# A change to a kernel

A Trainium2 kernel in raw Bass. Each change is traced through the code before it is run; then its result is given, and at the end why.

## The inputs

From the reference program:

~~~python
D_MODEL = 1024
BATCH = 1
SEQ = 512
DEPTH = 1
D_MIX = D_MODEL
DA_HEADS = 4
DA_HEAD_DIM = 64
DA_VAL_DIM = 2 * DA_HEAD_DIM
DA_QK = DA_HEADS * 2 * DA_HEAD_DIM
DA_WIDTH = DA_HEADS * DA_VAL_DIM
ML_HEADS = 4
ML_HEAD_DIM = (D_MIX - DA_WIDTH) // ML_HEADS
ML_WIDTH = ML_HEADS * ML_HEAD_DIM
ML_CONV = 4
ML_CHUNK = 64
IN_SPLITS = (DA_QK, DA_QK, DA_WIDTH, ML_WIDTH, ML_WIDTH, ML_WIDTH, ML_WIDTH, ML_HEADS, ML_HEADS)
N_IN = sum(IN_SPLITS)
MEM_LEN = 256
X_HEADS = 4
X_HEAD_DIM = D_MODEL // X_HEADS
N_GROUPS = 4
EXPERTS_PER_GROUP = 8
N_EXPERTS = N_GROUPS * EXPERTS_PER_GROUP
TOP_K = 2
D_EXPERT = 512
MOE_BLOCK = 128
Q_BLOCK = 128
ROPE_THETA = 10000.0
EPS = 1e-6
DEPTH_2 = 2
D_CONV = 512
CONV_WIDTH = 31
N_HEADS = 8
D_HEAD_OUT = 64
D_ATTN = N_HEADS * D_HEAD_OUT
D_MIX_2 = D_CONV + D_ATTN
Q_LORA = 256
KV_LORA = 128
N_IDX_HEADS = 8
D_IDX = 64
TOPK_MAX = 256
N_BUCKETS = 32
MAX_DISTANCE = 128
D_IN_PROJ = sum(SPLIT_SIZES)
_drawn_inputs = setup_inputs
def setup_inputs(seed=0):
    out = dict(first_inputs(seed))
    for name, value in second_inputs(seed + 1).items():
        if name != "x":
            out[name + "_2"] = value
    return out
def setup_inputs(seed=0):
    import zlib
    import numpy as np
    out = dict(_drawn_inputs(seed))
    spreads = {}
    factors = {'ml_conv_b': 3.072,
     'ml_norm_g': 3.132,
     'norm_x_g': 4.985,
     'norm_mem_g': 5.74,
     'b_router_group': 11.576,
     'b_router_expert': 5.286,
     'conv_b_2': 3.305,
     'conv_ln_b_2': 4.816,
     'q_norm_g_2': 3.356}
    for name, (base, spread) in spreads.items():
        noise = np.random.default_rng([zlib.crc32(name.encode()), seed]).standard_normal(out[name].shape)
        drawn = base * np.exp(spread * noise) if base else spread * noise
        out[name] = jnp.asarray(drawn.astype(out[name].dtype))
    for name, factor in factors.items():
        out[name] = (out[name] * factor).astype(out[name].dtype)
    return out
~~~

## The kernel

This version passes the check below. Parts that the changes do not touch are left out, as marked.

~~~python
import math
from contextlib import ExitStack
import numpy as np
import concourse.bass as bass
from concourse import mybir
F32 = mybir.dt.float32
U32 = mybir.dt.uint32
ALU = mybir.AluOpType
ACT = mybir.ActivationFunctionType
AX = mybir.AxisListType
T = 512
D = 1024
# ... lines 13 to 23 left out
    at, n = {}, 0
    for name, w in fields:
        at[name] = (n, w)
# ... lines 27 to 46 left out
        self.at = {}
        self.plan = None
    def step(self, *name):
        self.value += self.by
        if name:
            assert name not in self.at, name
            self.at[name] = self.value
        return self.sem, self.by
    def done(self, *name):
        return self.sem, (1 if self.plan is None else self.plan[name])
# ... lines 57 to 59 left out
        self.plan, self.at, self.value = self.at, {}, 0
# ... lines 61 to 64 left out
    def wait_ge(self, sem, value):
        if self.seen.get(sem.name, 0) < value:
            self.seen[sem.name] = value
            self.e.wait_ge(sem, value)
# ... lines 69 to 92 left out
    def at(self, *name):
        return self.views[self.of[name]]
class Ring:
# ... lines 96 to 117 left out
    def at(self, name, *shape):
        return self.views[self.slot[name]](*shape)
    def landed(self, name):
        return self.counts[self.slot[name]].done(*name)
# ... lines 122 to 131 left out
def build(nc, a, out):
    with ExitStack() as ctx:
# ... lines 134 to 171 left out
        k.banks = Banks([ctx.enter_context(nc.psum_tensor(f"bank{i}", [128, 512], F32))[:, :] for i in range(8)])
# ... lines 173 to 179 left out
        def P(name, lo=0, hi=None):
            at, w = P_AT[name]
            return prm[:, at + lo:at + (w if hi is None else hi)]
        k.C, k.P = C, P
# ... lines 184 to 188 left out
        k.HT = view(ht_at, 8, 512)
# ... lines 190 to 220 left out
def memory(k, view, small, base, ht_at):
# ... lines 222 to 262 left out
    k.QX = view(base + 4096, 8, 512)
    k.px = [view(base + 12288 + j * 256, 256) for j in range(8)]
    k.PX = [view(base + 14336 + j * 1024, 2, 512) for j in range(2)]
    k.gacc = view(base + 18164, 512)
# ... lines 267 to 274 left out
    k.f_ss = small(4)
    at = [base]
# ... lines 277 to 298 left out
    at[0] = base + 17140
# ... lines 300 to 302 left out
    at[0] = base + 18164
# ... lines 304 to 372 left out
def sp_first(k, sp):
    P, R = k.pe, k.ring
# ... lines 375 to 389 left out
    R.ends[Y_SLOT] = [(P, ("yT", 7))]
    R.ends[GATE_SLOT] = [(P, ("mlo", 3, 1))]
# ... lines 392 to 401 left out
    def w_xq_part(n):
        R.load(sp, ("w_xq", n), rows(k.a["w_xq"], 8, 1024)[:, :, n * 512:(n + 1) * 512], (8, 512), P, ("qx", 4 * n + 3))
# ... lines 404 to 414 left out
    R.ends[tokens] = [(P, ("xs", 7))]
    R.ends[cross] = [(P, ("xv", 3, 1))]
    R.ends[features] = [(P, ("lg", 1))]
    R.ends[router] = [(P, ("slot",)), (k.h3_out[0], ("h3", 2)), (k.h3_out[1], ("h3", 3))]
# ... lines 419 to 460 left out
def pe_gate(k, pe, l, n, among=range(8)):
    b = k.banks.take(pe, k.dve, "gc", l, n, among=among)
    pe.wait_ge(*k.dve.done("ada", l, 2, n))
    product(pe, b, [(k.C("ones"), k.gacc)]).then_inc(*k.pe.step("gc", l, n))
def pe_by_feature(k, pe, name, count, w, f, src, among=range(8)):
    b = k.banks.take(pe, count, *name, among=among)
    product(pe, b, [(w[:, c, f * 128:(f + 1) * 128], src[:, c, :]) for c in range(8)]).then_inc(*k.pe.step(*name))
def pe_by_token(k, pe, name, count, w, t, among=range(8)):
    b = k.banks.take(pe, count, *name, among=among)
    product(pe, b, [(k.HT[:, c, t * 128:(t + 1) * 128], w[:, c, :]) for c in range(8)]).then_inc(*k.pe.step(*name))
def pe_mixer_in(k, pe):
    P, A, V, B, R = k.pe, k.act, k.dve, k.banks, k.ring
    pe.wait_ge(*A.done("hT", "mix", 6))
    pe.wait_ge(*V.done("hT", "mix", 7))
    for g in range(8):
        w = R.at(("w_in", g // 4), 8, 512)
        pe.wait_ge(*R.landed(("w_in", g // 4)))
        pe_by_feature(k, pe, ("qk", g), A, w, g % 4, k.HT)
# ... lines 479 to 484 left out
    pe.wait_ge(*R.landed(("w_in", 2)))
# ... lines 486 to 495 left out
def pe_among(k, pe, what, i):
    P, A, V, R = k.pe, k.act, k.dve, k.ring
    if what == "gates":
        b = k.banks.take(pe, V, "gates", among=AMONG_BANKS)
        pe.wait_ge(*k.gw_in.done("gates"))
        for c in range(8):
            for m in range(2):
                ins = product(pe, b[32 * m:32 * m + 4, :], [(k.GW[:, c, 4 * m:4 * m + 4], k.HT[:, c, :])], c == 0, c == 7)
        ins.then_inc(*P.step("gates"))
    elif what == "mqk":
        pe.wait_ge(*R.landed(("w_in", 3 + i // 4)))
        pe_by_feature(k, pe, ("mqk", i), A, R.at(("w_in", 3 + i // 4), 8, 512), i % 4, k.HT, AMONG_BANKS)
    else:
        pe.wait_ge(*R.landed(("w_in", 5)))
        pe_by_token(k, pe, ("mv", i), A if i % 2 else V, R.at(("w_in", 5), 8, 512), i, AMONG_BANKS)
def pe_diff_attention(k, pe):
    P, A, V, B = k.pe, k.act, k.dve, k.banks
    pe.wait_ge(*V.done("rot", 7))
    for tick in range(2 * 15 + 7):
# ... lines 515 to 536 left out
        if tick in AMONG:
# ... lines 538 to 547 left out
def pe_mlstm(k, pe):
    P, A, V, B, R = k.pe, k.act, k.dve, k.banks, k.ring
    pe.wait_ge(*k.c2_in.done("consts"))
    for tick in range(2 * 3 + 3):
        for h, phase in live(tick, 4, 2, 2):
# ... lines 553 to 555 left out
            elif phase == 2:
# ... lines 557 to 561 left out
                pe.wait_ge(*R.landed(("w_in", 6)))
# ... lines 563 to 565 left out
                for u in range(2):
                    b = B.take(pe, V, "mlo", h, u)
                    pe.wait_ge(*V.done("mls", h, 3))
                    for t in (2 * u, 2 * u + 1):
                        i = product(pe, b[:, 129 * (t % 2):129 * (t % 2) + 129],
                                    [(k.pt[:, s, t * 128:(t + 1) * 128], k.MV[:, s, h, :]) for s in range(t + 1)])
                    i.then_inc(*P.step("mlo", h, u))
def pe_mem(k, pe):
    P, A, V, B, R = k.pe, k.act, k.dve, k.banks, k.ring
    pe_features(k, pe, "mem", k.M, 2)
    pe.wait_ge(*A.done("hT", "mem", 6))
    pe.wait_ge(*V.done("hT", "mem", 7))
    for n in range(2):
        w = R.at(("w_xk", n), 8, 512)
        pe.wait_ge(*R.landed(("w_xk", n)))
        for f in range(2):
            b = B.take(pe, A, "kx", n, f)
            for g in range(2):
                lo = (2 * f + g) * 128
                i = product(pe, b[:, g * 256:(g + 1) * 256], [(w[:, c, lo:lo + 128], k.memT[:, c, :]) for c in range(8)])
            i.then_inc(*P.step("kx", n, f))
    for n in range(2):
        w = R.at(("w_xv", n), 8, 512)
        pe.wait_ge(*R.landed(("w_xv", n)))
        for t in range(2):
            b = B.take(pe, A, "vx", n, t)
            product(pe, b, [(k.memT[:, c, t * 128:(t + 1) * 128], w[:, c, :]) for c in range(8)]).then_inc(*P.step("vx", n, t))
def pe_out(k, pe, name, src, tiles=[(t, n) for t in range(4) for n in range(2)]):
    B, R = k.banks, k.ring
    ws = [R.at((name, j), 4, 1024) for j in range(2)]
    for j in range(2):
        pe.wait_ge(*R.landed((name, j)))
    for t, n in tiles:
        b = B.take(pe, k.dve, "o", name, t, n, among=ROUTER_BANKS)
        product(pe, b, [(src[:, c, t * 128:(t + 1) * 128], ws[c // 4][:, c % 4, n * 512:(n + 1) * 512])
                        for c in range(8)]).then_inc(*k.pe.step("o", name, t, n))
def pe_cross(k, pe):
    P, A, V, B, R = k.pe, k.act, k.dve, k.banks, k.ring
    pe_features(k, pe, "x", k.XNx, 4)
    b = B.take(pe, V, "u")
# ... lines 606 to 622 stand in the diff
                                [(k.QX[:, 2 * h + c, t * 128:(t + 1) * 128], k.KX[:, 2 * h + c, :]) for c in range(2)])
                i.then_inc(*P.step("xs", s))
            elif phase == 3:
                b = B.take(pe, A, "xt", s)
                pe.wait_ge(*V.done("xp", s))
                for m in range(2):
                    for u in range(2):
                        i = pe.e.transpose(b[:, (m * 2 + u) * 128:(m * 2 + u + 1) * 128],
                                           k.px[(2 * s + u) % 8][:, m * 128:(m + 1) * 128], k.ident)
                i.then_inc(*P.step("xt", s))
            elif phase == 5 and v == 1:
                for c in range(2):
                    b = B.take(pe, A if c else V, "xv", h, c)
                    pe.wait_ge(*A.done("xt", s))
# ... lines 637 to 643 stand in the diff
def pe_router_turn(k, pe, t):
    for q in range(2):
        b = k.banks.take(pe, k.dve if q else k.act, "tr", t, q, among=ROUTER_BANKS)
        pe.wait_ge(*k.dve.done("xn", "f", t))
        for f in range(4):
            i = pe.e.transpose(b[:, f * 128:(f + 1) * 128],
                               k.XNf[t % 2].rearrange("p (q k) -> p k q", k=8)[:, 4 * q + f, :], k.ident)
        i.then_inc(*k.pe.step("tr", t, q))
def pe_router_logits(k, pe, u):
    w = k.WR
    pe.wait_ge(*k.wr_in.done("w"))
    b = k.banks.take(pe, k.act, "lg", u, among=ROUTER_BANKS)
    for t in (2 * u, 2 * u + 1):
        pe.wait_ge(*k.act.done("tr", t, 0))
        pe.wait_ge(*k.dve.done("tr", t, 1))
    product(pe, b[0:40, 0:256], [(w[:, c, :], k.HT[:, c, u * 256:u * 256 + 256]) for c in range(8)]).then_inc(*k.pe.step("lg", u))
def pe_router_tokens(k, pe, u):
    b = k.banks.take(pe, k.dve, "lt", u, among=ROUTER_BANKS)
    pe.wait_ge(*k.act.done("lg", u))
    for t in range(2):
        i = pe.e.transpose(b[:, t * 40:t * 40 + 40], k.LR[0:40, u, t * 128:t * 128 + 128], k.ident[0:40, 0:40])
    i.then_inc(*k.pe.step("lt", u))
def pe_router_ranks(k, pe, u):
    b = k.banks.take(pe, k.dve, "rk", u, among=ROUTER_BANKS)
    pe.wait_ge(*k.dve.done("as", u))
    own = (k.C("before"), k.AS[:, 2 * u:2 * u + 2, :].rearrange("p t e -> p (t e)"))
    earlier = (k.C("ones"), k.ASP[:, 2 * u:2 * u + 2, :].rearrange("p t e -> p (t e)"))
    product(pe, b[:, 0:64], [own], True, False)
    pe.wait_ge(*k.dve.done("asp", 2 * u))
    product(pe, b[:, 0:64], [earlier], False, True).then_inc(*k.pe.step("rk", u))
def pe_router_slots(k, pe, u):
    b = k.banks.at("slot") if u else k.banks.take(pe, k.dve, "slot", among=(7,))
    pe.wait_ge(*k.dve.done("ohs", u))
    pairs = [(k.OHS[:, q, :], k.AHV[:, q, :]) for q in range(4 * u, 4 * u + 4)]
    i = product(pe, b[:, 0:32], pairs, u == 0, u == 1)
    if u:
        i.then_inc(*k.pe.step("slot"))
def pe_router(k, pe):
# ... lines 682 to 687 stand in the diff
    pe_out(k, pe, "w_xo", k.OT, [(2, 1), (3, 0)])
    pe_router_turn(k, pe, 2)
    pe_out(k, pe, "w_xo", k.OT, [(3, 1)])
    pe_router_logits(k, pe, 0)
    pe_router_tokens(k, pe, 0)
    pe_router_turn(k, pe, 3)
    pe_router_logits(k, pe, 1)
    pe_router_tokens(k, pe, 1)
    pe_router_ranks(k, pe, 0)
    pe_router_slots(k, pe, 0)
    pe_router_ranks(k, pe, 1)
    pe_router_slots(k, pe, 1)
    b = B.take(pe, V, "cnt", among=(7,))
    pe.wait_ge(*V.done("asp", 3))
    product(pe, b[:, 0:32], [(k.C("ones"), k.ASP[:, 4, :])]).then_inc(*P.step("cnt"))
def pe_expert_rows(k, pe, e):
    b = k.banks.take(pe, k.dve, "xT", e)
    xg = k.xg[e % 2][0:BLK, :].rearrange("p (q k) -> p k q", k=8)
    pe.wait_ge(*k.xg_in[e % 2].done(e))
    for c in range(8):
        i = pe.e.transpose(b[:, c * BLK:(c + 1) * BLK], xg[:, c, :], k.ident[0:BLK, 0:BLK])
    i.then_inc(*k.pe.step("xT", e))
def pe_expert_up(k, pe, e):
    P, V, B, R = k.pe, k.dve, k.banks, k.ring
    j = e % 2
    w1, w3 = R.at(("w1", e), 8, 512), R.at(("w3", e), 8, 512)
    b = B.take(pe, V, "up", e)
    pe.wait_ge(*R.landed(("w1", e)))
    pe.wait_ge(*R.landed(("w3", e)))
    pe.wait_ge(*V.done("xT", e))
    for c in range(8):
        product(pe, b[0:BLK, :], [(k.xt[j][:, c, :], w1[:, c, :])], c == 0, c == 7)
        i = product(pe, b[64:128, :], [(k.xt[j][:, c, :], w3[:, c, :])], c == 0, c == 7)
    i.then_inc(*P.step("up", e))
def pe_expert_gated(k, pe, e):
    b = k.banks.take(pe, k.dve, "gT", e)
    hs = k.hs[e % 2][0:BLK, :].rearrange("p (q k) -> p k q", k=4)
    pe.wait_ge(*k.dve.done("up", e))
    for c in range(4):
        i = pe.e.transpose(b[:, c * BLK:(c + 1) * BLK], hs[:, c, :], k.ident[0:BLK, 0:BLK])
    i.then_inc(*k.pe.step("gT", e))
def pe_expert_down(k, pe, e):
    P, A, V, B, R = k.pe, k.act, k.dve, k.banks, k.ring
    w2 = R.at(("w2", e), 4, 1024)
    b = B.take(pe, A, "dn", e)
    pe.wait_ge(*R.landed(("w2", e)))
# ... lines 734 to 768 left out
def act_features(k, act, tag, nt, dst, scale, bias=None):
    for f in range(0, 8, 2):
        act.wait_ge(*k.pe.done("hT", tag, f))
        act.e.activation(dst[:, f, 0:nt * 128], k.banks.at("hT", tag, f)[:, 0:nt * 128], ACT.Identity,
                         scale=scale[:, f:f + 1],
# ... lines 774 to 777 left out
def act_mixer_in(k, act):
    P, A, V, B = k.pe, k.act, k.dve, k.banks
    for g in range(8):
# ... lines 781 to 783 left out
        act.e.activation(k.raw[g % 2], B.at("qk", g), ACT.Copy,
                         scale=0.125 if g < 4 else 1.0).then_inc(*A.step("qk", g))
# ... lines 786 to 799 left out
def act_diff_attention(k, act):
    P, A, V, B = k.pe, k.act, k.dve, k.banks
    for tick in range(2 * 15 + 5):
# ... lines 803 to 820 left out
        if tick == GATE_AT["softplus"]:
            act.wait_ge(*V.done("abs f"))
            act.e.activation(g0, g0, ACT.Exp, scale=-1.0).then_inc(*A.step())
            act.wait_ge(*A.last())
            act.e.activation(g0, g0, ACT.Ln, bias=1.0).then_inc(*A.step("softplus"))
        if tick == GATE_AT["exp"]:
            act.wait_ge(*V.done("g3"))
            act.e.activation(g3, g3, ACT.Exp, scale=-1.0).then_inc(*A.step("g3"))
# ... lines 829 to 833 left out
    P, A, V, B = k.pe, k.act, k.dve, k.banks
    act.wait_ge(*V.done("gs"))
    for tick in range(2 * 3 + 2):
        for h, phase in live(tick, 4, 2, 1):
            NB, NBM = k.nb[h % 2][:, 0:512], k.nb[h % 2][:, 512:1024]
            if phase == 0:
                act_copy(k, act, NB, B.at("mlb", h), "mlb", h)
                if h:
                    act_mo(k, act, h - 1)
            else:
                act.wait_ge(*V.done("nbm", h))
                for s in range(4):
                    lo = s * 128
                    bias = k.GS[:, s * 4 + h:s * 4 + h + 1]
                    if h:
                        act.wait_ge(*V.done("mls", h - 1, s))
                    if s < 3:
                        act.e.activation(k.wt[s][:, lo + 128:512], NB[:, lo + 128:512], ACT.Exp, bias=bias)
                    act.e.activation(k.wt[s][:, lo:lo + 128], NBM[:, lo:lo + 128], ACT.Exp,
                                     bias=bias).then_inc(*A.step("wt", h, s))
    act_mem_squares(k, act)
    act_mo(k, act, 3)
def act_mo(k, act, t):
    act_copy(k, act, k.MO[:, t, :], k.banks.at("mo", t), "mo", t)
def act_mem_squares(k, act):
    act.wait_ge(*k.m_in.done("mem"))
    for t in range(2):
        act.wait_ge(*k.act.last())
        act.e.activation(k.mj, k.M[:, t, :], ACT.Square, accum_out=k.m_ss[:, t:t + 1]).then_inc(*k.act.step("sq", "mem", t))
def act_mem(k, act):
    P, A, B = k.pe, k.act, k.banks
    act_features(k, act, "mem", 2, k.memT, k.P("gmem"))
    for n in range(2):
        for f in range(2):
            c = 4 * n + 2 * f
            act_copy(k, act, k.KX[:, c:c + 2, :], B.at("kx", n, f).rearrange("p (g m) -> p g m", g=2), "kx", n, f)
        for t in (2 * n, 2 * n + 1):
            act.wait_ge(*A.done("mo", t))
            act.e.activation(k.MO[:, t, :], k.MO[:, t, :], ACT.Sigmoid).then_inc(*A.step("mo gate", t))
    for n in range(2):
        for t in range(2):
            act_copy(k, act, k.VX[:, t, n * 512:(n + 1) * 512], B.at("vx", n, t), "vx", n, t)
def act_squares(k, act, junk, ss, tag, after, t):
    act.wait_ge(*k.dve.done(*after, t, 1))
# ... lines 878 to 883 stand in the diff
        act_squares(k, act, k.junkx, k.xx_ss, "x", ("o", "w_out"), t)
# ... lines 885 to 893 stand in the diff
            xs = k.XS[:, s % 8, :]
            if phase == 0:
                act.wait_ge(*V.done("xs", s))
                for u in range(2):
                    if s >= 4:
                        act.wait_ge(*P.done("xt", s - 4))
                    i = act.e.activation(k.px[(2 * s + u) % 8], B.at("xs", s)[:, 256 * u:256 * u + 256], ACT.Exp,
                                         bias=xs[:, u:u + 1], accum_out=xs[:, 2 + u:3 + u])
                i.then_inc(*A.step("xs", s))
            elif phase == 3:
                if h >= 2:
                    act.wait_ge(*P.done("xv", h - 2, 1))
                act_copy(k, act, k.PX[h % 2][:, :, v * 256:v * 256 + 256], B.at("xt", s).rearrange("p (m q) -> p m q", m=2),
# ... lines 907 to 912 stand in the diff
    act.wait_ge(*k.dve.done("xn", "f", t))
    act.e.dma_start(k.h3_d[t * 128:(t + 1) * 128, :], k.XNf[t % 2]).then_inc(*k.h3_out[t % 2].step("h3", t))
def act_router_turn(k, act, t):
    act_row_store(k, act, t)
    act_copy(k, act, k.HT[:, 0:4, t * 128:(t + 1) * 128], k.banks.at("tr", t, 0).rearrange("p (f s) -> p f s", f=4), "tr", t, 0)
def act_router_logits(k, act, u):
    act.wait_ge(*k.act.done("sq", "f", 3))
    act_copy(k, act, k.LR[0:40, u, :], k.banks.at("lg", u)[0:40, 0:256], "lg", u)
def act_router(k, act):
    P, A, V, B = k.pe, k.act, k.dve, k.banks
    for t in range(4):
        act.wait_ge(*V.done("o", "w_xo", t, 1))
        if t:
            act.wait_ge(*A.done("sq", "f", t - 1))
        act.e.activation(k.junkf, k.X[:, t, :], ACT.Square, accum_out=k.f_ss[:, t:t + 1]).then_inc(*A.step("sq", "f", t))
        if t:
            act_router_turn(k, act, t - 1)
    act_router_logits(k, act, 0)
    act_router_turn(k, act, 3)
    act_router_logits(k, act, 1)
    act.wait_ge(*V.done("tab"))
    act.e.dma_start(k.tab_d.rearrange("(p c) o -> p (c o)", p=128), k.TAB).then_inc(*k.tab.step("clear"))
def act_first(k, act):
    P, A, V, a = k.pe, k.act, k.dve, k.a
    c_first = C_AT["cos"][0]
    act.e.dma_start(k.cst[:, 0:c_first], a["consts"][:, 0:c_first]).then_inc(*k.c_in.step("consts"))
    act.e.dma_start(k.prm, a["params"]).then_inc(*k.c_in.step("params"))
    for t in range(4):
        act.wait_ge(*k.x_in[t].done("x"))
        if t:
            act.wait_ge(*A.last())
        act.e.activation(k.junk0, k.X[:, t, :], ACT.Square, accum_out=k.x_ss[:, t:t + 1]).then_inc(*A.step("sq", "mix", t))
    act.wait_ge(*k.c_in.done("params"))
    act.e.activation(k.CACT, k.P("c"), ACT.Silu).then_inc(*A.step("cact"))
    act.e.dma_start(k.cst[:, c_first:], a["consts"][:, c_first:]).then_inc(*k.c2_in.step("consts"))
    act_features(k, act, "mix", 4, k.HT, k.P("gmix"))
    act_mixer_in(k, act)
    act_diff_attention(k, act)
    act_mlstm(k, act)
    act_mem(k, act)
# ... lines 953 to 970 left out
def dve_features(k, dve, tag, nt, dst, scale, bias=None):
    for f in range(1, 8, 2):
        d, s = dst[:, f, 0:nt * 128], k.banks.at("hT", tag, f)[:, 0:nt * 128]
        dve.wait_ge(*k.pe.done("hT", tag, f))
        if bias is None:
            i = dve.e.tensor_scalar(d, s, scale[:, f:f + 1], None, ALU.mult)
        else:
            i = dve.e.tensor_scalar(d, s, scale[:, f:f + 1], bias[:, f:f + 1], ALU.mult, ALU.add)
# ... lines 979 to 985 left out
def dve_ada(k, dve, l, part, n, acc):
    w = k.ring.at(("ada", l, part, n), 8, 512)
    dve.wait_ge(*k.ring.landed(("ada", l, part, n)))
    dve.wait_ge(*k.act.done("cact"))
    dve.e.tensor_scalar(acc, w[:, 0, :], k.CACT[:, 0:1], None, ALU.mult).then_inc(*k.dve.step())
    for c in range(1, 8):
        dve.wait_ge(*k.dve.last())
        dve.e.scalar_tensor_tensor(out=acc, in0=w[:, c, :], scalar=k.CACT[:, c:c + 1], in1=acc, op0=ALU.mult,
                                   op1=ALU.add).then_inc(*(k.dve.step("ada", l, part, n) if c == 7 else k.dve.step()))
def dve_mod(k, dve, l, part):
# ... lines 996 to 1000 left out
    else:
# ... lines 1002 to 1005 left out
        dve.e.tensor_tensor(dst, dst, k.P(f"gpre{l}"), ALU.mult).then_inc(*V.step("scale", l))
def dve_mods(k, dve, i):
    l, part, n = MODS[i]
    dve_ada(k, dve, l, part, n, k.macc[:, n * 512:(n + 1) * 512])
def dve_mixer_in(k, dve):
    P, A, V, B, C = k.pe, k.act, k.dve, k.banks, k.C
# ... lines 1012 to 1044 left out
    P, V = k.pe, k.dve
# ... lines 1046 to 1055 left out
    P, A, V = k.pe, k.act, k.dve
# ... lines 1057 to 1086 left out
    P, A, V, B, C = k.pe, k.act, k.dve, k.banks, k.C
    for tick in range(2 * 15 + 7):
# ... lines 1089 to 1127 left out
    P, A, V, B, C = k.pe, k.act, k.dve, k.banks, k.C
    em = k.GS[:, 16:32].rearrange("p (t h) -> p t h", t=4)
    for tick in range(2 * 3 + 3):
# ... lines 1131 to 1170 left out
    P, A, V, G = k.pe, k.act, k.dve, k.pool
# ... lines 1172 to 1211 left out
        dve.wait_ge(*k.pe.done("o", name, t, n))
        dve.e.tensor_tensor(x, x, k.banks.at("o", name, t, n), ALU.add).then_inc(*k.dve.step("o", name, t, n))
def dve_residual(k, dve, name, tag, ss, put, between):
    for t in range(4):
        dve_add_out(k, dve, name, t)
        dve_mean_square(k, dve, ss[:, t:t + 1], D, tag, t)
        if t:
            put(k, dve, t - 1)
        between(k, dve, t)
    put(k, dve, 3)
def dve_mods_between(k, dve, t):
    if t == 0:
        dve_mods(k, dve, 5)
    elif t == 1:
        dve_mod(k, dve, 1, 0)
        dve_mods(k, dve, 6)
    elif t == 2:
        dve_mods(k, dve, 7)
def dve_put_x(k, dve, t):
    dve.wait_ge(*k.pool.done("root", "x", t))
    dve.e.tensor_scalar(k.XNx[:, t, :], k.X[:, t, :], k.xx_ss[:, t:t + 1], None, ALU.mult).then_inc(*k.dve.step("xn", "x", t))
def dve_put_f(k, dve, t):
    dve.wait_ge(*k.pool.done("root", "f", t))
    dve.wait_ge(*k.gain_in.done("ffn"))
    if t >= 2:
        dve.wait_ge(*k.pe.done("tr", t - 2, 1))
        dve.wait_ge(*k.h3_out[t % 2].done("h3", t - 2))
    dve.e.scalar_tensor_tensor(out=k.XNf[t % 2], in0=k.X[:, t, :], scalar=k.f_ss[:, t:t + 1], in1=k.gain, op0=ALU.mult,
                               op1=ALU.mult).then_inc(*k.dve.step("xn", "f", t))
def dve_gate(k, dve, l, n):
    V = k.dve
    dve.wait_ge(*k.pe.done("gc", l, n))
    dve.wait_ge(*k.bg_in.done("post", l, n))
    dve.e.tensor_tensor(k.BG, k.BG, k.banks.at("gc", l, n), ALU.add).then_inc(*V.step("gc", l, n))
    dve.wait_ge(*V.last())
    dve.e.tensor_tensor(k.GG[l][:, n * 512:(n + 1) * 512], k.BG, k.BP, ALU.mult).then_inc(*V.step("gg", l, n))
def dve_cross(k, dve):
    P, A, V, B = k.pe, k.act, k.dve, k.banks
    dve_features(k, dve, "x", 4, k.HT, k.P("gx"))
    dve_copy(k, dve, k.BG[0:8, 0:384], B.at("u")[0:8, 0:384], "u")
# ... lines 1252 to 1259 stand in the diff
            xs = k.XS[:, s % 8, :]
            if phase == 0:
                dve.wait_ge(*P.done("xs", s))
                dve.e.tensor_reduce(xs[:, 0:2], B.at("xs", s).rearrange("p (u m) -> p u m", u=2), AX.X, ALU.max,
                                    negate=True).then_inc(*V.step("xs", s))
            elif phase == 1:
                dve.wait_ge(*A.done("xs", s))
                dve.e.reciprocal(xs[:, 4:6], xs[:, 2:4]).then_inc(*V.step("xr", s))
            elif phase == 2:
                dve.wait_ge(*V.done("xr", s))
                for u in range(2):
                    p = k.px[(2 * s + u) % 8]
                    i = dve.e.tensor_scalar(p, p, xs[:, 4 + u:5 + u], None, ALU.mult)
# ... lines 1273 to 1280 stand in the diff
    V, C = k.dve, k.C
    def then(i, *name):
        i.then_inc(*V.step(*name))
        dve.wait_ge(*V.last())
    tiles = (2 * u, 2 * u + 1)
    two = slice(2 * u, 2 * u + 2)
    LG, GM, GI, EL, EM, EI = k.LG, k.GM, k.GI, k.EL, k.EM, k.EI
    dve.wait_ge(*k.pe.done("lt", u))
    then(dve.e.tensor_tensor(LG[:, two, :], k.banks.at("lt", u)[:, 0:80].rearrange("p (t g) -> p t g", t=2),
                             k.P("brout").unsqueeze(1).broadcast_to([128, 2, 40]), ALU.add), "lt", u)
    for t in tiles:
        then(dve.e.max(GM[:, t, :], LG[:, t, 0:8]))
        then(dve.e.max_index(GI[:, t, :], GM[:, t, :], LG[:, t, 0:8]))
    then(dve.e.tensor_copy(k.gif[:, two], GI[:, two, 0]))
    then(dve.e.tensor_tensor(k.OHG[:, two, :], C("iota", 0, 4).unsqueeze(1).broadcast_to([128, 2, 4]),
                             k.gif[:, two].unsqueeze(2).broadcast_to([128, 2, 4]), ALU.is_equal))
    if between:
        between()
    for t in tiles:
        then(dve.e.tensor_tensor(k.ELT[:, t, :].rearrange("p (g e) -> p g e", g=4),
                                 LG[:, t, 8:40].rearrange("p (g e) -> p g e", g=4),
                                 k.OHG[:, t, :].unsqueeze(2).broadcast_to([128, 4, 8]), ALU.mult))
    then(dve.e.tensor_reduce(EL[:, two, :], k.ELT[:, two, :].rearrange("p t (g e) -> p t e g", g=4), AX.X, ALU.add))
    for t in tiles:
        then(dve.e.max(EM[:, t, :], EL[:, t, :]))
        then(dve.e.max_index(EI[:, t, :], EM[:, t, :], EL[:, t, :]))
    EID = k.EID[:, two, :]
    then(dve.e.tensor_copy(EID, EI[:, two, 0:2]))
    then(dve.e.scalar_tensor_tensor(out=EID, in0=k.gif[:, two].unsqueeze(2).broadcast_to([128, 2, 2]), scalar=8.0, in1=EID,
                                    op0=ALU.mult, op1=ALU.add))
    AH = k.AH[:, 4 * u:4 * u + 4, :]
    then(dve.e.tensor_tensor(AH, C("iota", 0, 32).unsqueeze(1).broadcast_to([128, 4, 32]),
                             EID.rearrange("p t j -> p (t j)").unsqueeze(2).broadcast_to([128, 4, 32]), ALU.is_equal))
    AJ = AH.rearrange("p (t j) e -> p j t e", t=2)
    then(dve.e.tensor_tensor(k.AS[:, two, :], AJ[:, 0], AJ[:, 1], ALU.add), "as", u)
    if u == 0:
        dve.e.memset(k.ASP[:, 0, :], 0.0).then_inc(*V.step())
        dve.e.tensor_copy(k.ASP[:, 1, :], k.AS[:, 0, :]).then_inc(*V.step("asp", 0))
    else:
        then(dve.e.tensor_tensor(k.ASP[:, 3, :], k.ASP[:, 2, :], k.AS[:, 2, :], ALU.add), "asp", 2)
    dve.wait_ge(*V.last())
    dve.e.tensor_tensor(k.ASP[:, 2 * u + 2, :], k.ASP[:, 2 * u + 1, :], k.AS[:, 2 * u + 1, :], ALU.add).then_inc(*V.step("asp", 2 * u + 1))
    i = dve.e.tensor_tensor(k.AHV[:, 4 * u:4 * u + 4, :], AH,
                            C("slotm", 4 * u, 4 * u + 4).unsqueeze(2).broadcast_to([128, 4, 32]), ALU.mult)
    i.then_inc(*V.step("ahv", u))
def dve_router_place(k, dve, u):
    V, C = k.dve, k.C
    four = slice(4 * u, 4 * u + 4)
    rank = k.banks.at("rk", u)[:, 0:64].rearrange("p (t e) -> p t e", t=2).unsqueeze(2).broadcast_to([128, 2, 2, 32])
    dve.wait_ge(*k.pe.done("rk", u))
    dve.e.tensor_tensor(k.PP[:, four, :].rearrange("p (t j) e -> p t j e", t=2), rank,
                        k.AH[:, four, :].rearrange("p (t j) e -> p t j e", t=2), ALU.mult).then_inc(*V.step("rk", u))
    dve.wait_ge(*V.last())
    dve.e.tensor_reduce(k.RK[:, four], k.PP[:, four, :], AX.X, ALU.add).then_inc(*V.step())
    dve.wait_ge(*V.last())
    dve.e.tensor_tensor(k.OHS[:, four, :], C("iota").unsqueeze(1).broadcast_to([128, 4, 128]),
                        k.RK[:, four].unsqueeze(2).broadcast_to([128, 4, 128]), ALU.is_equal).then_inc(*V.step("ohs", u))
def dve_router(k, dve):
    P, A, V, B, C = k.pe, k.act, k.dve, k.banks, k.C
    def then(i, *name):
        i.then_inc(*V.step(*name))
        dve.wait_ge(*V.last())
    for t in range(4):
        dve_add_out(k, dve, "w_xo", t)
        dve_mean_square(k, dve, k.f_ss[:, t:t + 1], D, "f", t)
        if t == 2:
            dve_gate(k, dve, 1, 1)
# ... lines 1348 to 1353 stand in the diff
    dve_router_pick(k, dve, 1)
    dve_router_place(k, dve, 1)
    b = B.at("slot")
    dve.wait_ge(*P.done("slot"))
    then(dve.e.tensor_scalar(k.IDA[0:64, :], b[0:64, 0:32], -float(T), -float(T), ALU.is_ge, ALU.mult))
    dve.e.scalar_tensor_tensor(out=k.IDX[0:64, :], in0=b[0:64, 0:32], scalar=2.0 * T, in1=k.IDA[0:64, :], op0=ALU.add,
                               op1=ALU.add).then_inc(*V.step("idx"))
    dve.e.tensor_scalar(k.IDY, b[:, 0:32], 2.0, C("high2"), ALU.mult, ALU.add).then_inc(*V.step("slot"))
def dve_router_weights(k, dve, part):
    P, A, V, B, C = k.pe, k.act, k.dve, k.banks, k.C
    def then(i, *name):
        i.then_inc(*V.step(*name))
        dve.wait_ge(*V.last())
    if part == 0:
        dve.e.tensor_tensor(k.GE, k.LG[:, :, 0:4], k.GM[:, :, 0:1].broadcast_to([128, 4, 4]), ALU.subtract).then_inc(*V.step("ge"))
        dve.e.tensor_tensor(k.ex, k.EM[:, :, 1], k.EM[:, :, 0], ALU.subtract).then_inc(*V.step("ex"))
        dve.e.tensor_copy(k.CN, B.at("cnt")[:, 0:32]).then_inc(*V.step("cnt"))
    elif part == 1:
        eid8 = k.EID.rearrange("p t j -> p (t j)")
        then(dve.e.scalar_tensor_tensor(out=k.DST, in0=eid8, scalar=float(CAP), in1=k.RK, op0=ALU.mult, op1=ALU.add))
        then(dve.e.tensor_copy(k.DSTU, k.DST))
        then(dve.e.tensor_copy(k.SIDU, C("slotid")), "dst")
    elif part == 2:
        dve.wait_ge(*A.done("ex"))
        then(dve.e.tensor_reduce(k.gw, k.GE, AX.X, ALU.add))
        then(dve.e.reciprocal(k.gw, k.gw))
        then(dve.e.tensor_scalar(k.dn4, k.ex, 1.0, None, ALU.add))
        then(dve.e.reciprocal(k.dn4, k.dn4))
        then(dve.e.tensor_tensor(k.W12[:, 0, :], k.gw, k.dn4, ALU.mult))
        then(dve.e.tensor_tensor(k.W12[:, 1, :], k.W12[:, 0, :], k.ex, ALU.mult))
def dve_router_extra(k, dve, part):
    V, C = k.dve, k.C
    def then(i, *name):
        i.then_inc(*V.step(*name))
        dve.wait_ge(*V.last())
    CN, NB, XC, CU = k.CN, k.NB, k.XC, k.CU
    turns = C("iota", 0, NX)
    xe, xb = k.xe[:, 0:NX], k.xb[:, 0:NX]
    if part == 0:
        then(dve.e.tensor_scalar(NB, CN, float(BLK), None, ALU.is_gt))
        for lim in range(2 * BLK, CAP, BLK):
# ... lines 1395 to 1415 left out
    P, V, B = k.pe, k.dve, k.banks
# ... lines 1417 to 1425 left out
    P, V, B = k.pe, k.dve, k.banks
# ... lines 1427 to 1430 left out
def dve_first(k, dve):
    P, A, V, G = k.pe, k.act, k.dve, k.pool
# ... lines 1433 to 1436 left out
    dve_features(k, dve, "mix", 4, k.HT, k.P("gmix"))
# ... lines 1438 to 1462 left out
        i = dve.e.tensor_scalar(k.DG[:, q, :], k.ident, k.W12[:, j, t:t + 1], None, ALU.mult)
    i.then_inc(*V.step("dg"))
def pool_root(k, pool, ss, *name):
    pool.wait_ge(*k.dve.done("ms", *name))
    pool.e.tensor_tensor(ss, ss, k.C("half").broadcast_to([128, ss.shape[1]]), ALU.pow).then_inc(*k.pool.step("root", *name))
def pool_gate_rows(k, pool, l, n):
    for what, dst, name in (("bias", k.BG, "b_gate"), ("post", k.BP, "g_post")):
        pool.e.dma_start(dst, k.a[f"{name}{l}"][:, n * 512:(n + 1) * 512].broadcast_to([128, 512])).then_inc(
            *k.bg_in.step(what, l, n))
def pool_gather(k, pool, e):
    j = e % 2
    if e >= 2:
        pool.wait_ge(*k.pe.done("xT", e - 2))
    pool.e.indirect_dma_start(
        out=k.xg[j][0:BLK, :], out_offset=None, in_=k.h3_d,
        in_offset=bass.IndirectOffsetOnAxis(ap=k.IDX[0:BLK, e:e + 1], axis=0), bounds_check=T - 1,
        oob_is_err=False).then_inc(*k.xg_in[j].step(e))
def pool_scatter(k, pool, e):
    pool.wait_ge(*k.act.done("dn", e))
    pool.e.indirect_dma_start(
        out=k.y_d.rearrange("r (n c) -> (r n) c", n=2),
        out_offset=bass.IndirectOffsetOnAxis(ap=k.IDY[:, e:e + 1], axis=0), in_=k.yb[e % 2], in_offset=None,
        bounds_check=4 * T - 1, oob_is_err=False).then_inc(*k.y_out[e % 2].step(e))
def pool_table(k, pool, q):
    pool.wait_ge(*k.tab.done("clear"))
    pool.wait_ge(*k.dve.done("dst"))
    pool.e.indirect_dma_start(
        out=k.tab_d, out_offset=bass.IndirectOffsetOnAxis(ap=k.DSTU[:, q:q + 1], axis=0),
        in_=k.SIDU[:, q:q + 1], in_offset=None).then_inc(*k.scat.step(q))
def pool_first(k, pool):
    P, A, V = k.pe, k.act, k.dve
    pool.wait_ge(*k.c_in.done("params"))
    for t in range(4):
        pool_root(k, pool, k.x_ss[:, t:t + 1], "mix", t)
    for t in range(2):
        pool_root(k, pool, k.m_ss[:, t:t + 1], "mem", t)
    pool_root(k, pool, k.s4, "da")
    pool_root(k, pool, k.s5, "ml")
    for t in range(4):
        pool_root(k, pool, k.xx_ss[:, t:t + 1], "x", t)
# ... lines 1503 to 1511 stand in the diff
        pool.e.memset(k.xg[j], 0.0).then_inc(*k.pool.step("xg", j))
    pool.wait_ge(*V.done("idx"))
    pool.wait_ge(*k.pool.done("xg", 1))
    for t in (2, 3):
        pool.wait_ge(*k.h3_out[t % 2].done("h3", t))
    pool_gather(k, pool, 0)
    pool_gather(k, pool, 1)
    for e in range(NE + 1):
        if e + 2 < NE:
            pool_gather(k, pool, e + 2)
        if e:
            pool_scatter(k, pool, e - 1)
        if 2 <= e < 10:
            pool_table(k, pool, e - 2)
def overflow(k, sp, pe, act, dve, pool):
    P, A, V, B, C, o = k.pe, k.act, k.dve, k.banks, k.C, k.over
    w1r = k.a["w1"].rearrange("e (p k) n -> e p k n", k=8)
    w3r = k.a["w3"].rearrange("e (p k) n -> e p k n", k=8)
    w2r = k.a["w2"].rearrange("e (p k) n -> e p k n", k=4)
    tabr = k.tab_d.rearrange("(u s) o -> u s o", s=BLK)
    y_h = k.y_d.rearrange("r (n c) -> (r n) c", n=2)
    xg, xt, hs, ht, yb = k.xg[0][0:BLK, :], k.xt[0], k.hs[0][0:BLK, :], k.ht[0], k.yb[0]
    w1, w3, w2 = k.ring.views[SLOTS](8, 512), k.ring.views[SLOTS + 1](8, 512), k.ring.views[SLOTS + 2](4, 1024)
    bx, bu, bh, bd = k.banks.views[0:4]
    sp.wait_ge(*P.done("dn", NE - 1))
    sp.wait_ge(*k.scat.done(7))
    pe.wait_ge(*A.done("dn", NE - 1))
    act.wait_ge(*k.y_out[0].done(NE - 2))
    pool.wait_ge(*P.done("xT", NE - 1))
    for eng in (sp, pe, act, dve, pool):
        eng.wait_ge(*V.done("extra"))
    _, (total,) = k.nc.values_load_multi_w_load_instructions(k.XT_[0:1, 0:1], min_val=0, max_val=NX)
    with k.nc.If(total > 0):
        for x in range(NX):
            with k.nc.If(total > x):
                ev = sp.e.value_load(k.XE[0:1, x:x + 1], min_val=0, max_val=NE - 1)
                rv = sp.e.value_load(k.XR[0:1, x:x + 1], min_val=0, max_val=NE * CAP // BLK)
                slots = tabr[bass.ds(rv, 1), :, :].rearrange("u s o -> (u s) o")
                for h in range(2):
                    sp.e.dma_start(k.IXR[64 * h:64 * h + 64, 0:1], slots).then_inc(o["idx"], 16)
# ... lines 1552 to 1613 left out
    P, A, V, R = k.pe, k.act, k.dve, k.ring
# ... lines 1615 to 1655 left out
LN_AT = {"mu": 42, "sub": 43, "var": 46, "rstd": 48, "scale": 49}
POOLED, OWN = (0, 1, 3), 2
def pe_glu(k, pe, l, f, name):
    pe.wait_ge(*k.ring.landed((name, l)))
    pe_by_feature(k, pe, (name, l, f), k.dve if name == "u" else k.act, k.ring.at((name, l), 8, 512), f, k.HT,
                  U_BANKS[f] if name == "u" else G_BANKS[f])
def pe_ht(k, pe, l, t):
    B, among = k.banks, HT_BANKS[t]
# ... lines 1664 to 1670 left out
def pe_c(k, pe, l, t):
    w = k.ring.at(("c", l), 8, 456)
    b = k.banks.take(pe, k.dve, "c", l, t, among=C_BANKS[t])
    pe.wait_ge(*k.ring.landed(("c", l)))
    pe.wait_ge(*k.act.done("hT", l, t, 0))
    pe.wait_ge(*k.dve.done("hT", l, t, 1))
    product(pe, b[:, 0:456], [(k.HT[:, c, t * 128:(t + 1) * 128], w[:, c, :]) for c in range(8)]).then_inc(*k.pe.step("c", l, t))
# ... lines 1678 to 1685 left out
def pe_out_part(k, pe, l, t, n, half, among):
    B, R = k.banks, k.ring
    b = B.take(pe, k.dve, "o2", l, t, n, among=among) if half else B.at("o2", l, t, n)
    w = R.at((f"w2_out{l}", half), 4, 1024)
    pe.wait_ge(*R.landed((f"w2_out{l}", half)))
# ... lines 1691 to 1693 left out
def pe_attend(k, pe, l):
    P, A, V, B, R = k.pe, k.act, k.dve, k.banks, k.ring
    w_uv = k.W_UV[l]
    for tick in range(TICKS):
# ... lines 1698 to 1733 left out
        if tick in GC_AT:
            pe.wait_ge(*R.landed(("gc", l)))
            f = GC_AT[tick]
            b = B.take(pe, A, "gc2", l, f, among=(6, 7))
            product(pe, b, [(R.at(("gc", l), 8, 512)[:, c, f * 128:(f + 1) * 128], k.HT[:, c, :])
# ... lines 1739 to 1756 left out
        if tick in OUT_AT:
            pe.wait_ge(*V.done("uv", l, 0, 1))
            pe_out_part(k, pe, l, 0, OUT_AT[tick], 1, (6, 7))
def pe_layer(k, pe, l):
    P, A, V, B, R = k.pe, k.act, k.dve, k.banks, k.ring
# ... lines 1762 to 1782 left out
    pe.wait_ge(*R.landed(("w_qidx", l)))
# ... lines 1784 to 1794 left out
    pe.wait_ge(*R.landed(("ga", l)))
    for f in range(4):
        pe_by_feature(k, pe, ("ga2", l, f), A, R.at(("ga", l), 8, 512), f, k.HT, EARLY)
    w = R.at(("w_uq", l), 2, 1024)
    pe.wait_ge(*R.landed(("w_uq", l)))
# ... lines 1800 to 1808 left out
    pe.wait_ge(*R.landed(("w_pw2", l)))
# ... lines 1810 to 1831 left out
def pe_second(k, pe):
    fh = k.ring.at(("fh",), 8, 256)
    pe.wait_ge(*k.ring.landed(("fh",)))
# ... lines 1835 to 1841 left out
def act_ht(k, act, l, t):
    scale, shift, b = k.MOD[:, 2 * l + 1, :], k.MOD[:, 2 * l, :], k.banks.at("hT", l, t, 0)
    act.wait_ge(*k.pe.done("hT", l, t, 0))
    for f in range(4):
        i = act.e.activation(k.HT[:, f, t * 128:(t + 1) * 128], b[:, f * 128:(f + 1) * 128], ACT.Identity,
                             scale=scale[:, f:f + 1], bias=shift[:, f:f + 1])
    i.then_inc(*k.act.step("hT", l, t, 0))
def act_c(k, act, l, t):
    A, b = k.act, k.banks.at("c", l, t)
# ... lines 1851 to 1853 left out
    act.e.activation(k.csq[:, 0:256], b[:, 0:256], ACT.Square, scale=1.0 / 16, accum_out=k.c_ss[t][:, 0:1])
    act.e.activation(k.csq[:, 256:384], b[:, 256:384], ACT.Square, scale=128 ** -0.5,
# ... lines 1856 to 1870 left out
def act_attend(k, act, l):
    P, A, V, B = k.pe, k.act, k.dve, k.banks
    for tick in range(TICKS):
        for s, phase in live(tick, len(ATTEND), 2, 8):
# ... lines 1875 to 1877 left out
            if phase == 1:
                act.wait_ge(*V.done("as", l, s))
                for j in range(g):
                    e = E[:, j * nk:(j + 1) * nk]
                    i = act.e.activation(e, e, ACT.Exp, scale=-1.0 if g == 1 else 1.0, bias=ds[:, j:j + 1],
# ... lines 1883 to 1888 left out
            elif phase == 8 and (h0 + g) % 4 == 0:
# ... lines 1890 to 1892 left out
                act.e.activation(k.tmp[6 + half], B.at("ao", l, t, half), ACT.Identity, scale=k.P(f"kvg{l}"),
# ... lines 1894 to 1903 left out
def act_tap(k, act, l, i):
# ... lines 1905 to 1907 left out
    if j == 0:
        act.wait_ge(*k.dve.done("u", l, f))
        act.e.activation(k.YC[:, f, :], x, ACT.Identity, scale=w,
                         bias=k.P(f"convb{l}", f, f + 1)).then_inc(*k.act.step("prod", l, f, j))
    else:
# ... lines 1913 to 1916 left out
        act.e.activation(k.prod[l][n % 4], x, ACT.Identity, scale=w, bias=0.0).then_inc(*k.act.step("prod", l, f, j))
# ... lines 1918 to 1922 left out
def act_layer(k, act, l):
    P, A, V, B = k.pe, k.act, k.dve, k.banks
    if l == 0:
        for t in range(4):
            act.wait_ge(*k.pool.done("root", "first", 0, t))
            act.e.activation(k.X[:, t, :], k.XG[:, t, :], ACT.Copy, scale=k.s1[:, 2 * t:2 * t + 1]).then_inc(*A.step("x1", t))
# ... lines 1929 to 1936 left out
    for i, dst, gain in ((0, k.CQ[:, 0, :], k.P(f"qg{l}", 0, 1)), (2, k.KV, k.P(f"kvg{l}"))):
        act.wait_ge(*P.done("cT", l, i))
        act.e.activation(dst, B.at("cT", l, i), ACT.Identity, scale=gain, bias=0.0).then_inc(*A.step("cT", l, i))
# ... lines 1940 to 1954 left out
    for h in range(8):
        act.wait_ge(*P.done("qq", l, h))
        act.e.activation(k.QQ[l][:, h, :], B.at("qq", l, h), ACT.Copy, scale=128 ** -0.5).then_inc(*A.step("qq", l, h))
    act_attend(k, act, l)
    for f in range(4):
        act.wait_ge(*(V.done("ln", l, f) if f < 3 else V.done("rstd", l)))
        act.e.activation(k.YC[:, f, :], k.YC[:, f, :], ACT.Silu, scale=k.P(f"lng{l}", f, f + 1),
# ... lines 1962 to 1964 left out
    for t in range(4):
        for n in range(2):
# ... lines 1967 to 1969 left out
            act.e.activation(k.jk[:, n * 512:(n + 1) * 512], B.at("o2", l, t, n), ACT.Square, scale=1.0 / 32,
# ... lines 1971 to 1980 left out
def act_sum_squares(k, act, t):
    s1 = k.s1[:, 2 * t:2 * t + 2]
    act.wait_ge(*k.act.last())
    if t % 2 == 0:
        act.wait_ge(*k.dve.done("first", t))
        act.e.activation(k.junky, k.X[:, t, :], ACT.Square, scale=1.0 / 32,
                         accum_out=s1[:, 0:1]).then_inc(*k.act.step("sq", "first", t))
    else:
        for n in range(2):
            act.wait_ge(*k.pe.done("ys", t, n))
            act.e.activation(k.junky[:, n * 512:(n + 1) * 512], k.banks.at("ys", t, n), ACT.Square, scale=1.0 / 32,
                             accum_out=s1[:, n:n + 1]).then_inc(*k.act.step("ys", t, n))
def act_row_squares(k, act, t):
    act.wait_ge(*k.act.last())
    act.wait_ge(*k.dve.done(*(("ys", t, 1) if t % 2 else ("xg", t))))
    act.e.activation(k.junky, k.XG[:, t, :], ACT.Square, scale=1.0 / 32,
                     accum_out=k.s2[:, t:t + 1]).then_inc(*k.act.step("sq", "xg", t))
def act_second(k, act):
    P, A, V = k.pe, k.act, k.dve
    for g in range(4):
        act.wait_ge(*P.done("fl", g))
        for q in range(2):
            h = 2 * g + q
            i = act.e.activation(k.TB[:, h, :], k.banks.at("fl", g)[:, q * 256:(q + 1) * 256], ACT.Identity, scale=1.0,
# ... lines 2005 to 2019 left out
def dve_ht(k, dve, l, t):
    scale, shift, b = k.MOD[:, 2 * l + 1, :], k.MOD[:, 2 * l, :], k.banks.at("hT", l, t, 1)
    dve.wait_ge(*k.pe.done("hT", l, t, 1))
    for f in range(4):
        i = dve.e.tensor_scalar(k.HT[:, 4 + f, t * 128:(t + 1) * 128], b[:, f * 128:(f + 1) * 128],
                                scale[:, 4 + f:5 + f], shift[:, 4 + f:5 + f], ALU.mult, ALU.add)
# ... lines 2026 to 2079 left out
def dve_attend(k, dve, l, tap):
    P, A, V, B = k.pe, k.act, k.dve, k.banks
    for tick in range(TICKS):
# ... lines 2083 to 2133 left out
        if tick == LN_AT["scale"]:
# ... lines 2135 to 2140 left out
    P, A, V, G, B = k.pe, k.act, k.dve, k.pool, k.banks
# ... lines 2142 to 2201 left out
    V, A, x, s1 = k.dve, k.act, k.X[:, t, :], k.s1[:, 2 * t:2 * t + 2]
# ... lines 2203 to 2248 left out
def pool_second(k, pool):
    for t in range(4):
        pool_root(k, pool, k.s1[:, 2 * t:2 * t + 1], "first", 0, t)
        pool_root(k, pool, k.s2[:, t:t + 1], "first", 1, t)
    for l in range(2):
        for t in range(4):
            pool_root(k, pool, k.c_ss[t], "c", l, t)
# ... lines 2256 to 2264 left out
        for t in range(4):
            pool_root(k, pool, k.ps[t][:, 4 * l:4 * l + 1], "post", l, t)
            if l == 0:
                pool_root(k, pool, k.n_ss[t], "pre", t)
# ... lines 2269 to 2277 left out
        at, w = C_AT[name]
# ... lines 2279 to 2316 left out
def arrange(inputs):
# ... lines 2318 to 2320 left out
        at, w = P_AT[name]
# ... lines 2322 to 2364 left out
    for n in ("w_in", "w_out", "w_xq", "w_xk", "w_xv", "w_xo"):
# ... lines 2366 to 2377 left out
~~~

## The check

Each version is built for the chip and then run in the instruction-level simulator with its race detector on. The run must end, and the outputs must be finite and agree with the reference within bounds. A version can fail by a data race, a semaphore race, a deadlock, NaN or inf, wrong values, a read of memory that it has not written, or a refusal by the build. The simulator fills memory that was never written with NaN and refuses most reads of bytes that still belong to an earlier tile.

## Change 1, to the kernel above

~~~diff
--- before.py
+++ after.py
@@ -606,17 +606,17 @@
     product(pe, b[0:8, 0:384], [(k.P("relb")[0:32, :], k.C("bucket")[0:32, :])]).then_inc(*P.step("u"))
     pe.wait_ge(*A.done("hT", "x", 6))
     pe.wait_ge(*V.done("hT", "x", 7))
-    for n in range(2):
-        pe.wait_ge(*R.landed(("w_xq", n)))
-        for f in range(4):
-            pe_by_feature(k, pe, ("qx", 4 * n + f), A, R.at(("w_xq", n), 8, 512), f, k.HT)
-        pe_gate(k, pe, 0, n)
-    pe.wait_ge(*A.done("qx", 7))
+    pe.wait_ge(*R.landed(("w_xq", 0)))
+    for f in range(4):
+        pe_by_feature(k, pe, ("qx", f), A, R.at(("w_xq", 0), 8, 512), f, k.HT)
+    pe_gate(k, pe, 0, 0)
+    pe.wait_ge(*R.landed(("w_xq", 1)))
     for tick in range(7 + 6):
         for s, phase in live(tick, 8, 1, 5):
             h, v = divmod(s, 2)
             if phase == 0:
                 b = B.take(pe, A, "xs", s)
+                pe.wait_ge(*A.done("qx", 2 * h + 1))
                 for u in range(2):
                     t = 2 * v + u
                     i = product(pe, b[:, 256 * u:256 * u + 256],
@@ -637,7 +637,10 @@
                     lo = (2 * h + c) * 128
                     product(pe, b, [(k.VX[:, m, lo:lo + 128], k.PX[h % 2][:, m, :])
                                     for m in range(2)]).then_inc(*P.step("xv", h, c))
-    pe_gate(k, pe, 1, 0)
+        if tick < 4:
+            pe_by_feature(k, pe, ("qx", 4 + tick), A, R.at(("w_xq", 1), 8, 512), tick, k.HT)
+        elif tick == 6:
+            pe_gate(k, pe, 0, 1)
     pe.wait_ge(*A.done("xv", 3, 1))
     pe.wait_ge(*V.done("xv", 3, 0))
 ROUTER_BANKS = range(7)
@@ -682,6 +685,7 @@
     P, A, V, B = k.pe, k.act, k.dve, k.banks
     pe_out(k, pe, "w_xo", k.OT, [(0, 0), (0, 1), (1, 0)])
     pe_router_turn(k, pe, 0)
+    pe_gate(k, pe, 1, 0, ROUTER_BANKS)
     pe_out(k, pe, "w_xo", k.OT, [(1, 1), (2, 0)])
     pe_router_turn(k, pe, 1)
     pe_gate(k, pe, 1, 1, ROUTER_BANKS)
@@ -878,6 +882,9 @@
     if t:
         act.wait_ge(*k.act.done("sq", tag, t - 1))
     act.e.activation(junk, k.X[:, t, :], ACT.Square, accum_out=ss[:, t:t + 1]).then_inc(*k.act.step("sq", tag, t))
+def act_qx(k, act, f):
+    act.wait_ge(*k.pe.done("qx", f))
+    act.e.activation(k.QX[:, f, :], k.banks.at("qx", f), ACT.Copy, scale=1.0 / 16).then_inc(*k.act.step("qx", f))
 def act_cross(k, act):
     P, A, V, B = k.pe, k.act, k.dve, k.banks
     for t in range(4):
@@ -885,9 +892,8 @@
     act_features(k, act, "x", 4, k.HT, k.P("gx"))
     act.wait_ge(*V.done("u"))
     act.e.dma_start(k.u_d, k.BG[0:8, 0:384]).then_inc(*k.u_out.step("u"))
-    for f in range(8):
-        act.wait_ge(*P.done("qx", f))
-        act.e.activation(k.QX[:, f, :], B.at("qx", f), ACT.Copy, scale=1.0 / 16).then_inc(*A.step("qx", f))
+    for f in range(4):
+        act_qx(k, act, f)
     for tick in range(7 + 6):
         for s, phase in live(tick, 8, 1, 5):
             h, v = divmod(s, 2)
@@ -907,6 +913,8 @@
                          "xt", s)
             elif phase == 5 and v == 1:
                 act_copy(k, act, k.OT[:, 2 * h + 1, :], B.at("xv", h, 1), "xv", h, 1)
+        if tick < 4:
+            act_qx(k, act, 4 + tick)
     act.wait_ge(*P.done("xs", 7))
     act.e.dma_start(k.gain, k.a["gffn"].broadcast_to([128, 1024])).then_inc(*k.gain_in.step("ffn"))
 def act_row_store(k, act, t):
@@ -1252,8 +1260,6 @@
     dve_ada(k, dve, 0, 2, 0, k.gacc)
     dve_gate(k, dve, 0, 0)
     dve_ada(k, dve, 0, 2, 1, k.gacc)
-    dve_gate(k, dve, 0, 1)
-    dve_ada(k, dve, 1, 2, 0, k.gacc)
     for tick in range(7 + 6):
         for s, phase in live(tick, 8, 1, 5):
             h, v = divmod(s, 2)
@@ -1273,8 +1279,9 @@
                 i.then_inc(*V.step("xp", s))
             elif phase == 5 and v == 1:
                 dve_copy(k, dve, k.OT[:, 2 * h, :], B.at("xv", h, 0), "xv", h, 0)
-    dve_gate(k, dve, 1, 0)
-    dve_ada(k, dve, 1, 2, 1, k.gacc)
+        if tick == 7:
+            dve_gate(k, dve, 0, 1)
+    dve_ada(k, dve, 1, 2, 0, k.gacc)
 def dve_router_turn(k, dve, t):
     dve_copy(k, dve, k.HT[:, 4:8, t * 128:(t + 1) * 128], k.banks.at("tr", t, 1).rearrange("p (f s) -> p f s", f=4), "tr", t, 1)
 def dve_router_pick(k, dve, u, between=None):
@@ -1348,6 +1355,9 @@
         dve_put_f(k, dve, t)
         if t < 3:
             dve_router_turn(k, dve, t)
+        if t == 0:
+            dve_gate(k, dve, 1, 0)
+            dve_ada(k, dve, 1, 2, 1, k.gacc)
     dve.e.memset(k.TAB, 2 * T).then_inc(*V.step("tab"))
     dve_router_pick(k, dve, 0, lambda: dve_router_turn(k, dve, 3))
     dve_router_place(k, dve, 0)
@@ -1503,9 +1513,11 @@
     pool.wait_ge(*k.u_out.done("u"))
     pool_gate_rows(k, pool, 0, 0)
     for l, n in GATES[1:]:
+        if (l, n) == (1, 1):
+            pool_root(k, pool, k.f_ss[:, 0:1], "f", 0)
         pool.wait_ge(*V.done("gg", *GATES[2 * l + n - 1]))
         pool_gate_rows(k, pool, l, n)
-    for t in range(4):
+    for t in range(1, 4):
         pool_root(k, pool, k.f_ss[:, t:t + 1], "f", t)
     pool.wait_ge(*P.done("o", "w_xo", 3, 1))
     for j in range(2):
~~~

### Trace

1. The hunks, in order.
 - pe_cross, before the loop: qx 0..3 and gate (0,0) stay; qx 4..7 and gate (0,1) leave; the single wait on ("qx",7) becomes `A.done("qx", 2 * h + 1)` per xs.
 - pe_cross, in the loop: qx 4+tick for ticks 0..3, gate (0,1) at tick 6; gate (1,0) leaves the end.
 - pe_router: gate (1,0) after turn 0, among banks 0..6.
 - ACT: helper `act_qx`; QX 0..3 before the loop, 4..7 at the ends of ticks 0..3.
 - dve_cross: gate (0,1) moves to tick 7, ada (1,2,0) to after the loop; gate (1,0) and ada (1,2,1) leave.
 - dve_router: those two come at the end of t == 0.
 - pool_first: root ("f",0) precedes the wait for gg (1,0); later roots run t = 1..3.

2. QX read after write. xs s reads `k.QX[:, 2 * h + c, ...]`, c = 0, 1. For s = 0 the indices are 0, 1 and the wait is qx 1; for s = 3 they are 2, 3 with qx 3; for s = 4 they are 4, 5 with qx 5; for s = 7 they are 6, 7 with qx 7. PE issues qx 5 at tick 1 and qx 7 at tick 3; xs 4 comes at tick 4 and xs 6 at tick 6. The reads are covered.

3. Did the removed ("qx",7) wait cover other data? KX is written by ACT in `act_mem`, ahead of all qx steps on one counter, so reaching qx 1 also passes kx. VX is read by xv, which waits `A.done("xt", s)`, later still. HT is awaited by `hT x 6` and `hT x 7` before qx 0. HT is next rewritten by the router turns. Those wait on PE transposes issued after qx 7, and the Trainium skill says matmuls complete in program order. Closed by that order.

4. Do PE, ACT and DVE deadlock in the first ticks? Tick 0: PE takes xs 0, waits qx 1, then issues qx 4. ACT has done qx 0..3, waits V xs 0 (DVE waits P xs 0), writes px, then copies qx 4. DVE reaches its loop after gate (0,0), whose `product` PE issued before the loop, and after ada (0,2,1). Ada (0,2,1) follows gate (0,0)'s wait, so gacc is not overwritten under gc (0,0). Tick 3: PE xs 3, xt 0 (waits xp 0, from DVE tick 2), qx 7. No engine waits on a later tick of another.

5. Could a bank wait close a cycle? The body of `Banks.take` is left out; `take(pe, count, *name)` names the reader, and an oldest-first reuse is tried. The takes are qx0..3, gc00, xs0, qx4, xs1, qx5, xs2, qx6, xs3, xt0, qx7, xs4, xt1. Eight back from xt0 is gc00, read by DVE before its loop; from qx7 it is xs0, released by ACT in tick 0; from xs4 it is qx4, copied by ACT in tick 0. After gc01 at tick 6 come xs7, xt4, xt5, xv10, xv11, xt6, xt7: gc01's bank returns only around tick 10, and DVE empties it at tick 7. Under that order there is no cycle.

6. Gate (0,1). PE at tick 6 waits `dve.done("ada", 0, 2, 1)`, done before DVE's loop. DVE at tick 7 first needs P xs 7, which PE issues just after the gate, and then waits gc (0,1) and bg_in post (0,1). Pool issued those rows after gg (0,0). Ada (1,2,0), the next write of gacc, stands after the DVE gate that waited for PE's read. Closed by `dve.wait_ge(*k.pe.done("gc", l, n))`.

7. BG and BP. Pool overwrites them only after the previous gg. The first load follows `u_out.done("u")`, after DVE's u copy and ACT's store. The row order (0,0), (0,1), (1,0), (1,1) is unchanged. Each waiter takes post, the second 16 of the pair, and the next pair starts only after gg. The Trainium skill on DMA warns that an intermediate semaphore value does not say which bytes landed; here the wait is for the full count.

8. Does Pool's root move close a cycle? Pool: wait gg (0,1), rows (1,0), root f 0, wait gg (1,0), rows (1,1), root f 1. DVE at t = 0: add_out, mean square f 0, put_f 0 (needs root f 0), turn 0, gate (1,0) (needs gc and rows (1,0)), ada (1,2,1). At t = 1 put_f needs root f 1, and gg (1,0) is already done. With root f 0 left after the wait, DVE and Pool would have blocked each other; the pool hunk removes exactly that. At t = 2 gate (1,1) needs rows (1,1), issued by then.

9. Router PE. The takes among seven begin o00, o01, o10, tr00, tr01, gc10, o11, o20, tr10, tr11, gc11, o21, o30. ACT's copy of tr00 waits V o(1,1), whose matmul comes before tr00's bank returns at gc11. o30 reuses gc10's bank, read at DVE t = 0. No cycle under oldest-first reuse. Slot and cnt use bank 7, which no gate here touches.

10. gacc, GG and the arena. gacc at base + 18164 was already read by gate (1,1) in the router, after its write at the end of dve_cross, so its address was in use across this span; now it holds (1,2,0) and then (1,2,1). Ada (1,2,1) follows DVE's wait on gc (1,0), so PE has finished reading. GG halves are only written later; their readers are left out, but gate (1,1) is later still and has not moved. QX, in the view base + 4096, is last read by xs 7, the end named by `R.ends[tokens]`. Gate (0,1) stays ahead of xs 7 on PE, and px and PX keep their waits.

11. w_xq 1 is now held until qx 7 at tick 3, the very end event its load names. Ada (1,2,0) is released after the DVE loop, with no need of w_xo. Ada (1,2,1) is now released only after router t = 0, which needs w_xo through o00, o01 and o10. Does w_xo's load sit behind ada (1,2,1)'s release on the SP queue? The SP order and the slot count are left out. A cycle would require w_xo, or a load ahead of it, to reuse that very slot. No printed line shows this, so the suspicion stays open but unsupported.

12. Operands. `act_qx` keeps the operands of the old copy: PSUM in, SBUF out, immediate scale. `pe_gate` takes `b` whole, [128, 512] fp32, one bank. No name is stepped twice: qx 0..3 and 4..7, four gates and root f 0..3 each appear once.

13. Weighing. Every moved access keeps its producer wait, and the counters are renumbered by the plan. The riskiest new access is xs 4 reading QX 4 and 5 while later features are still being written; `pe.wait_ge(*A.done("qx", 2 * h + 1))` closes it. The residual risk is a deadlock through the unseen ring order around ada (1,2,1). The forecast is a pass.

Verdict before the run: it passes the check (chance of passing: 80 in 100).

### Result

The version passed the check. It also gave the right result on a Trainium2 chip.

## Why change 1 passed

A near version deadlocked:

~~~text
DeadlockException: Deadlock detected!
simulate(): machine quiescent with 40 timeline(s) still parked — deadlock:
  core 0 I-117: parked on SemWait { wait: SyncWait { sync_type: semaphore, id: 102, ant_name: Some("dve"), wait_mode: sem_ge_imm, wait_value: Some(473), wait_reg: None }, receive_overhead_ns: 0 }
  core 0 I-1344: parked on SemWait { wait: SyncWait { sync_type: semaphore, id: 102, ant_name: Some("dve"), wait_mode: sem_ge_imm, wait_value: Some(462), wait_reg: None }, receive_overhead_ns: 29 }
[cut]
~~~

From that version to this one:

~~~diff
--- before.py
+++ after.py
@@ -1514,7 +1514,9 @@
     pool_gate_rows(k, pool, 0, 0)
     for l, n in GATES[1:]:
+        if (l, n) == (1, 1):
+            pool_root(k, pool, k.f_ss[:, 0:1], "f", 0)
         pool.wait_ge(*V.done("gg", *GATES[2 * l + n - 1]))
         pool_gate_rows(k, pool, l, n)
-    for t in range(4):
+    for t in range(1, 4):
         pool_root(k, pool, k.f_ss[:, t:t + 1], "f", t)
     pool.wait_ge(*P.done("o", "w_xo", 3, 1))
~~~

The change could most easily have broken at the in-order queues of Pool and DVE. In the router at t = 0, DVE runs `dve_put_f`, which waits `k.pool.done("root", "x"...)`'s counterpart, `k.pool.done("root", "f", t)`, and only then reaches the added `dve_gate(k, dve, 1, 0)`, which steps gg (1,0). Pool, in its gate loop at (1,1), waits for gg (1,0) through `V.done("gg", *GATES[2 * l + n - 1])`. With every f root after that loop, Pool waits for a gg that DVE issues after root f 0, and DVE waits for root f 0 that Pool issues after that gg.

The line that keeps it right is `pool_root(k, pool, k.f_ss[:, 0:1], "f", 0)`, placed before the wait when `(l, n) == (1, 1)`; `range(1, 4)` avoids a second step of that name.

The near version differs only there and deadlocked. Its two printed waits are both on semaphore `dve`, for 473 and 462. The message does not name the waiters' source lines; likely one of the parked waits is Pool's on gg (1,0). The DVE side is not in the uncut lines. The rule comes from the code: each engine's waits follow program order, and two queues must not each wait on a later step of the other.

The version passed the simulator and gave the right result on the chip.

The trace in hindsight. Step 8 decided it: it traced root f 0, put_f, gate (1,0) and gg (1,0), and stated that the unmoved root would have "blocked each other", which the near version's deadlock bears out.

Step 10's "GG halves are only written later" holds for the two halves that move, those of gate (0,1) and gate (1,0); gates (0,0) and (1,1) keep their places.

Step 5 rested on a guess at `Banks.take` ("oldest-first reuse is tried"), as did the bank recount in step 9; step 11 rested on the left-out SP order and slot count. The pass settles both doubts for this build: no cycle through the banks or the ring. Step 10's readers of GG are left out too, and the race detector found nothing there.

To carry over. When a step is moved later on one engine's queue, check every wait on that step in another in-order queue, and whether that queue still owes the first engine something behind the wait.
